# A change to a kernel

A Trainium2 kernel in raw Bass. Each change is traced through the code before it is run; then its result is given, and at the end why.

## The inputs

From the reference program:

~~~python
D_MODEL = 1024
BATCH = 1
SEQ = 512
DEPTH = 4
N_MIXERS = 3
N_A_LAYERS = (DEPTH + 2) // 3
N_B_LAYERS = (DEPTH + 1) // 3
N_C_LAYERS = DEPTH // 3
NORM_EPS = 1e-6
NEG_BIG = -1e30
LB_FLOOR = 1e-30
A_WIDTH = D_MODEL
A_HEAD_DIM = 128
A_HEADS = A_WIDTH // A_HEAD_DIM
A_CHUNK = 64
B_HEAD_DIM = 64
B_HEADS = D_MODEL // B_HEAD_DIM
B_WIDTH = B_HEADS * B_HEAD_DIM
DILATED_GROUPS = ((128, 1), (512, 4), (2048, 16))
B_N_GROUPS = len(DILATED_GROUPS)
ALIBI_MAX_EXP = 8.0
C_WIDTH = D_MODEL
C_CHUNK = 128
C_GROUPS = 8
C_GROUP_DIM = C_WIDTH // C_GROUPS
kernel_name = 'hybrid_hgrn2_dilated_gmlp'
_drawn_inputs = setup_inputs
def setup_inputs(seed: int = 0) -> dict:
    key = jax.random.key(seed)
    ks = jax.random.split(key, 16)
    nrm = jax.random.normal
    f32 = jnp.float32
    return {
        'x': nrm(ks[0], (BATCH, SEQ, D_MODEL), f32),
        'norm_w': 1.0 + 0.02 * nrm(ks[1], (DEPTH, D_MODEL), f32),
        'a_w_in': nrm(ks[2], (N_A_LAYERS, D_MODEL, 4 * A_WIDTH), f32) * D_MODEL ** -0.5,
        'a_lower_bounds': 0.1 * nrm(ks[3], (N_A_LAYERS, A_WIDTH), f32),
        'a_o_norm_w': 1.0 + 0.02 * nrm(ks[4], (N_A_LAYERS, A_HEAD_DIM), f32),
        'a_w_out': nrm(ks[5], (N_A_LAYERS, A_WIDTH, D_MODEL), f32) * A_WIDTH ** -0.5,
        'b_w_in': nrm(ks[6], (N_B_LAYERS, D_MODEL, (3 * B_N_GROUPS + 1) * B_WIDTH), f32) * D_MODEL ** -0.5,
        'b_q_norm_w': 1.0 + 0.02 * nrm(ks[7], (N_B_LAYERS, B_N_GROUPS, B_HEAD_DIM), f32),
        'b_k_norm_w': 1.0 + 0.02 * nrm(ks[8], (N_B_LAYERS, B_N_GROUPS, B_HEAD_DIM), f32),
        'b_w_out': nrm(ks[9], (N_B_LAYERS, B_WIDTH, D_MODEL), f32) * B_WIDTH ** -0.5,
        'c_w_in': nrm(ks[10], (N_C_LAYERS, D_MODEL, 3 * C_WIDTH), f32) * D_MODEL ** -0.5,
        'c_v_norm_w': 1.0 + 0.02 * nrm(ks[11], (N_C_LAYERS, C_WIDTH), f32),
        'c_v_norm_b': 0.02 * nrm(ks[12], (N_C_LAYERS, C_WIDTH), f32),
        'c_w_s': nrm(ks[13], (N_C_LAYERS, C_GROUPS, C_CHUNK, C_CHUNK), f32) * C_CHUNK ** -0.5,
        'c_b_s': 1.0 + 0.1 * nrm(ks[14], (N_C_LAYERS, C_GROUPS, C_CHUNK), f32),
        'c_w_out': nrm(ks[15], (N_C_LAYERS, C_WIDTH, D_MODEL), f32) * C_WIDTH ** -0.5,
    }
def setup_inputs(seed=0):
    import zlib
    import numpy as np
    out = dict(_drawn_inputs(seed))
    spreads = {}
    factors = {'a_lower_bounds': 8.0,
     'a_o_norm_w': 3.845,
     'b_q_norm_w': 8.0,
     'b_k_norm_w': 8.0,
     'c_v_norm_w': 8.0,
     'c_v_norm_b': 8.0}
    for name, (base, spread) in spreads.items():
        noise = np.random.default_rng([zlib.crc32(name.encode()), seed]).standard_normal(out[name].shape)
        drawn = base * np.exp(spread * noise) if base else spread * noise
        out[name] = __import__('jax').numpy.asarray(drawn.astype(out[name].dtype))
    for name, factor in factors.items():
        out[name] = (out[name] * factor).astype(out[name].dtype)
    return out
~~~

## The kernel

This version passes the check below. Parts that the changes do not touch are left out, as marked.

~~~python
from contextlib import ExitStack
import numpy as np
import concourse.bass as bass
from concourse import mybir
F32 = mybir.dt.float32
F32R = mybir.dt.float32r
U8 = mybir.dt.uint8
ALU = mybir.AluOpType
ACT = mybir.ActivationFunctionType
AX = mybir.AxisListType.X
P = 128
D = 1024
S = 512
KT = D // P
TT = S // P
HEADS = D // P
# ... lines 17 to 21 left out
A_PARTS = (1, 0, 2, 3)
# ... lines 23 to 33 left out
WINDOW = 32
WINDOWS = P // WINDOW
VISIT_ENDS = (WINDOWS, 2 * WINDOWS, 3 * WINDOWS, 4 * WINDOWS)
# ... lines 37 to 42 left out
QUAD_MASK = 3 * WINDOW // 2
QUAD_AT = ((1, 0), (0, 192), (1, 192))
MASKS = WINDOW + WINDOW // 2 + QUAD_MASK * (len(QUADS) - 1)
SCRATCH = 15664
SMALL_CONSTANTS = 10
GELU_SCALE = 2 * (2 / np.pi) ** 0.5
# ... lines 49 to 51 left out
V_MOVED = HEADS - 1
O_MOVED = HEADS - 3
B_UNITS = 8
B_BANKS = B_UNITS + 2
V0_BANK, GATE_BANK = 4, 9
# ... lines 57 to 62 stand in the diff
EXPS_AT = (8.5, 16.5, 30, 36)
NORMAL_AT = (10.4, 18, 34, 44.1)
TURN_AT = (15, 23, 40, 49)
# ... lines 66 to 86 left out
def shape_constants():
# ... lines 88 to 90 left out
    s = np.arange(P)[:, None] % WINDOW
    masks = np.zeros((P, MASKS), np.uint8)
    masks[:, :WINDOW] = s == np.arange(WINDOW)
    masks[:, WINDOW:3 * WINDOW // 2] = s == 2 * np.arange(WINDOW // 2)
    at = 3 * WINDOW // 2
    for m in QUADS[:-1]:
        for blocks, back in (((1, 2, 3), 1), ((2, 3), 2), ((3,), 3)):
            t = np.array([h + i * m + u for h in range(0, WINDOW, 4 * m) for i in blocks for u in range(m)])
# ... lines 99 to 101 left out
    before = np.where(j >= i, j - i - P, MASKED)
# ... lines 103 to 111 left out
def build(nc, x, norm_w, a_w_in, a_lower_bounds, a_o_norm_w, a_w_out, b_w_in, b_q_norm_w, b_k_norm_w,
# ... lines 113 to 117 left out
    def sem(name):
        return ctx.enter_context(nc.semaphore(name))
    with ctx:
# ... lines 121 to 135 left out
        vec = sb("vec", [P, 40])
        bound = sb("bound", [P, 5, 2, HEADS])
        with nc.sbuf_tensor("e_op", [P, 2, TT, KT, P], F32R) as e_op:
# ... lines 139 to 144 stand in the diff
            n = int(np.prod(shape))
            assert start + n <= SCRATCH
            v = scratch[:, start:start + n]
            if len(shape) == 2:
                v = v.rearrange("p (a b) -> p a b", a=shape[0])
            if len(shape) == 3:
                v = v.rearrange("p (a b c) -> p a b c", a=shape[0], b=shape[1])
            return v, start + n
        zeros, ones_row = scratch[:, 0:P], scratch[0:1, P:2 * P]
        at = 0
        a_qq, at = carve(at, 6, S)
        a_qq = a_qq.rearrange("p (h x) s -> p h x s", h=2)
        a_q, a_k12 = a_qq[:, :, 0], a_qq[:, :, 2]
        a_k, at = carve(at, 2, S)
        a_t, at = carve(at, 2, 2 * S)
        a_v, at = carve(at, 2, S)
        a_gate, at = carve(at, 2, S)
        a_sig, at = carve(at, 3, S)
        a_vq, at = carve(at, 4, TT, WINDOW)
        a_sd, at = carve(at, TT, P)
        a_st, at = carve(at, 3, P)
        a_sqf, at = carve(at, S)
        a_onf, at = carve(at, S)
        a_sq, a_on = (of.rearrange("p (t c) -> p t c", t=TT) for of in (a_sqf, a_onf))
        a_ss, at = carve(at, 3, TT)
        a_qk, at = carve(at, S + S // 2)
        a_sw, at = carve(at, TT, WINDOW)
        a_ones, at = carve(at, WINDOW)
        a_q1, at = carve(at, 2, S)
        a_q2, at = carve(at, 3, S)
        a_kt = a_q2[:, 1, 0:3 * P].rearrange("p (t c) -> p t c", t=3)
        a_mask = sb("a_mask", [P, MASKS], U8)
        at = 0
        b_qk, at = carve(at, 6, S)
        b_v0, at = carve(at, TT, P)
        b_sg, at = carve(at, S)
        b_g, at = carve(at, 2, S)
        b_lse, _ = carve(at, 2, S)
        b_s0, at = carve(at, 2, 2, 256)
        b_wt, _ = carve(at, 2, S)
        b_s1, at = carve(at, 2, 2, 256)
        b_s = (b_s0, b_s1)
        b_w, b_t = b_wt[:, 0], b_wt[:, 1]
        b_pt, at = carve(at, 2, S)
        b_p = (b_pt, b_qk[:, 0:2], b_pt, b_qk[:, 0:2])
        b_raw, at = carve(at, 3 * TT, 256)
        b_v, at = carve(at, 2, 2 * TT, P)
# ... lines 192 to 197 stand in the diff
        b_m, at = carve(at, 4 * B_SLOTS)
        b_l, at = carve(at, 4 * B_SLOTS)
        b_rl, at = carve(at, 4 * B_SLOTS)
        b_lnl, at = carve(at, 4 * B_SLOTS)
        slope = sb("slope", [P, 48])
        at = 0
        c_v, at = carve(at, TT, D)
        c_base, at = carve(at, HEADS, P)
        c_ones, at = carve(at, P)
        c_ws, at = carve(at, HEADS, P)
        c_wt, at = carve(at, HEADS, P)
        c_bs, at = carve(at, HEADS, P)
        c_sp, at = carve(at, S)
        c_x2, at = carve(at, 2, S)
        c_z, at = carve(at, 2, S)
        c_u, at = carve(at, 2, S)
        c_g, at = carve(at, 2, S)
        c_st, at = carve(at, TT, 12)
        c_mv, at = carve(at, TT, 4)
        causal, at = carve(at, P)
# ... lines 218 to 269 left out
        qf_done = sem("qf_done")
        qk_done = sem("qk_done")
        q_done = sem("q_done")
# ... lines 273 to 278 stand in the diff
        v_landed = sem("v_landed")
        o_turned = sem("o_turned")
        o_stored = sem("o_stored")
# ... lines 282 to 303 left out
        broot_done = sem("broot_done")
        qn_done = sem("qn_done")
        qkT_ready = sem("qkT_ready")
        qkT_done = sem("qkT_done")
        s_ready = sem("s_ready")
# ... lines 309 to 314 left out
        bo_ready = sem("bo_ready")
# ... lines 316 to 328 left out
        brs_done = sem("brs_done")
# ... lines 330 to 359 left out
        def columns(w, col):
            return w[:, bass.ds(col, P)].rearrange("(k p) c -> p k c", p=P)
        def static(v):
            return isinstance(v, int)
        def iterations(body):
            for i in range(HEADS + 2):
                body(*divmod(i, 2), i < HEADS, 1 <= i <= HEADS, i >= 2)
# ... lines 367 to 382 left out
                return (obank, spare)
            return turn
        def q_level(r, side):
# ... lines 386 to 391 stand in the diff
            start = 2 * S - 2 * S // m
            return a_t[:, side, start:start + S // m].rearrange("p (b u) -> p b u", u=u)
        def keys_from(u):
# ... lines 395 to 412 left out
        def _(sp):
            def load(slot, src, n):
                if static(n):
                    if n >= RAW:
                        sp.wait_ge(lo_done, n - (RAW - 1))
                    sp.dma_start(raw[:, slot], src).then_inc(raw_landed[slot], 16)
                else:
                    split = sp.to_reg(n - (RAW - 1))
                    sp.dma_start(raw[:, slot], src).wait_op(lo_done, split, "sem-ge").then_inc(raw_landed[slot], 16)
            def load_columns(n0, w, cols):
                for c, col in enumerate(cols):
                    load((n0 + c) % RAW, columns(w, col), n0 + c)
            def load_first(n, chunks):
                for c in chunks:
                    w, col = ((a_w_in[n // 3], A_PARTS[c] * D) if n % 3 == 0 else
                              (b_w_in[0], B_PARTS[c] * D) if n == 1 else (c_w_in[0], D + c * P))
                    load((IN0[n] + c) % RAW, columns(w, col), IN0[n] + c)
            def move_v(idx, i):
                head = HEADS * idx + i
                sp.wait_ge(v_act, head + 1)
                if head:
                    sp.wait_ge(o_ready, head)
                for q in range(4):
                    of = a_v[q * WINDOW:(q + 1) * WINDOW, i % 2].rearrange("a (w c) -> a w c", w=WINDOWS)
                    sp.dma_start(v_store[:, :, q].rearrange("w a c -> a w c"), of).then_inc(v_stored, 16)
                sp.wait_ge(v_stored, 64 * (i + 1 + (V_MOVED + HEADS) * idx))
                sp.dma_start(a_vq.rearrange("p q t b -> p (q t b)"),
                             v_store.rearrange("w a q c -> (w a) (q c)")).then_inc(v_landed, 16)
            def move_o(idx, i):
                sp.wait_ge(o_turned, i - 1 + O_MOVED * idx)
                for w in range(WINDOWS):
                    of = a_sqf[w * WINDOW:(w + 1) * WINDOW].rearrange("b (q c) -> b q c", q=4)
                    sp.dma_start(o_store[:, :, w].rearrange("q b c -> b q c"), of).then_inc(o_stored, 16)
                sp.wait_ge(o_stored, 64 * (i - 1 + O_MOVED * idx))
                sp.dma_start(a_onf, o_store.rearrange("q b w c -> (q b) (w c)")).then_inc(o_landed, 16)
            def load_a(n, w, w_out):
                idx = n // 3
                for r in range(HEADS + 2):
                    for c, part in enumerate(A_PARTS):
                        if r >= HEADS:
                            load_columns(OUT0[n] + (r - HEADS) * 4 + c, w_out, [((r - HEADS) * 4 + c) * P])
                        elif r or c >= (RAW if n else 2):
                            load_columns(IN0[n] + r * 4 + c, w, [part * D + r * P])
                        if c == 1 and 2 <= r < V_MOVED + 2:
# ... lines 457 to 480 stand in the diff
                            if not static(col):
                                col = sp.snap(col)
                            load(landed(IN0[n], per, j, par, c)[0], columns(w, col), chunk(IN0[n], per, j, par, c))
                iterations(body)
            sp.dma_start(norm_row, norm_w[0:1, :]).then_inc(s_nrow, 16)
            for t in range(TT):
                sp.dma_start(xt[:, t], x[0, t * P:(t + 1) * P, :]).then_inc(s_x[t], 16)
                if t in (1, 2):
                    load(t - 1, columns(a_w_in[0], A_PARTS[t - 1] * D), t - 1)
            for n in range(layers):
                w_out = (a_w_out, b_w_out, c_w_out, a_w_out)[n][n // 3]
                if n:
                    load_first(n, (0, 1))
                    sp.wait_ge(y_lo, KT * n)
                    sp.dma_start(norm_b, norm_w[n:n + 1, :].to_broadcast([P, D])).then_inc(s_normw, 16)
# ... lines 496 to 498 left out
                if n == 1:
                    sp.wait_ge(y_done, KT)
                    sp.dma_start(b_dist, c_negdist).then_inc(s_dist, 16)
                    load_layer(n, b_w_in[0], B_PARTS)
                if n == 2:
                    sp.wait_ge(y_done, 2 * KT)
                    sp.dma_start(causal, c_causal).then_inc(s_cvec, 16)
                    sp.dma_start(c_ws, c_w_s[0].rearrange("g t s -> t g s")).then_inc(s_cvec, 16)
                    sp.dma_start(c_bs, c_b_s[0:1].to_broadcast([P, HEADS, P])).then_inc(s_cvec, 16)
                    load_columns(IN0[n] + RAW, c_w_in[0], [D + c * P for c in range(RAW, C_V_CHUNKS)])
                    load_columns(IN0[n] + C_V_CHUNKS, c_w_in[0],
                                 [part * D + g * P for g in range(HEADS) for part in (0, 2)])
# ... lines 511 to 517 stand in the diff
            for t, cols, units in pieces:
                sp.wait_ge(x_new, (layers - 1) * OUT_UNITS + units)
                sp.dma_start(out[0, t * P:(t + 1) * P, cols], xt[:, t, cols]).then_inc(s_out, 16)
            sp.wait_ge(s_out, 16 * len(pieces))
# ... lines 522 to 577 left out
        def _(pe):
# ... lines 579 to 681 left out
            def tile_unit(t, part):
                cols = slice(part * 256, part * 256 + 256)
                pe.wait_ge(lo_done, IN0[1] + 2 + 2 * part)
# ... lines 685 to 704 left out
            def layer_a(n, idx):
                H0 = HEADS * idx
                def body(j, par, proj, mix, end):
# ... lines 708 to 767 left out
                    def states():
                        pe.wait_ge(kT_done, h + 1)
                        if proj:
                            pe.wait_ge(v_landed, V_MOVES * (i + V_MOVED * idx))
# ... lines 772 to 880 left out
                    for ks in range(len(A_PARTS) * KT):
                        c, k = divmod(ks, KT)
# ... lines 883 to 886 left out
                        elif proj and not (last_proj and c == 3):
# ... lines 888 to 896 left out
            def layer_b(n):
                def body(j, par, proj, mix, end):
# ... lines 899 to 902 left out
                    def turn_qk(b, h=h, later=later):
                        g, part = divmod(b, 2)
                        if b < 6:
                            pe.wait_ge(qn_done, h * 3 + (g + 1))
                        else:
                            pe.wait_ge(v0_turned, h + 1)
                        if b >= 2:
                            pe.wait_ge(qkT_done, h * B_TURNS + (b - 1))
                        elif later:
                            pe.wait_ge((w_copied, w_diff)[b], h)
                        for t in range(TT):
                            of = b_raw[:, g * 4 + t, part * P:(part + 1) * P]
                            last = nc.tensor.transpose(turn[b % 2][:, t * P:(t + 1) * P], of, ident[:])
                        last.then_inc(qkT_ready, 1)
                    def scores(w):
                        stream = w // 2
                        if w % 2 == 0:
                            pe.wait_ge(qkT_done, h * B_TURNS + (6 if stream else 2))
                        if w == 0 and later:
                            pe.wait_ge(s_biased, h * B_SLOTS - 1)
# ... lines 923 to 925 left out
                        if w == 2:
                            pe.wait_ge(s_biased, h * B_SLOTS + 1)
                        if w == 3:
                            pe.wait_ge(pT_act, h * B_SLOTS + 2)
                            pe.wait_ge(pT_dve, h * B_SLOTS + 2)
                        for k in range(2):
# ... lines 932 to 934 left out
                            for g in (1, 2) if stream else (0,):
                                for e in range(2):
# ... lines 937 to 941 left out
                                    last = nc.tensor.matmul(slot_half(slot_banks[w][e], k)[:, to], b_qk[head, 2 * g, tile],
                                                            b_qk[head, 2 * g + 1, keys], start=True, stop=True)
                                    if k == 1 and g != 1:
                                        last.then_inc(s_ready, 1)
                    def turn_p(w):
                        pe.wait_ge(p_done, h * B_SLOTS + (w + 1))
                        if w == 2:
# ... lines 949 to 955 stand in the diff
                                k, key = divmod(at, 2 * P)
                                last = nc.tensor.transpose(turn[e][:, at:at + P], b_s[w % 2][:, k, e, key:key + P], ident[:])
                            last.then_inc(pT_ready, 1)
                    def values(w):
                        stream = w // 2
                        pe.wait_ge(pT_act, h * B_SLOTS + (w + 1))
                        pe.wait_ge(pT_dve, h * B_SLOTS + (w + 1))
                        if w == 0:
                            pe.wait_ge(s_biased, h * B_SLOTS + 2)
                            pe.wait_ge(v0_landed, 64 * (h + 1))
                        for at in range(keys_from(w), 4 * P, P):
                            k, c = divmod(at // P, 2)
# ... lines 968 to 974 left out
                        last.then_inc(bo_ready, 1)
                    def turn_lse():
                        pe.wait_ge(lse_done, h + 1)
                        pe.wait_ge(pT_act, h * B_SLOTS + B_SLOTS)
                        pe.wait_ge(pT_dve, h * B_SLOTS + B_SLOTS)
# ... lines 980 to 984 left out
                    def bank_free(v):
# ... lines 986 to 988 left out
                        elif v == V0_BANK + 2:
                            pe.wait_ge(v0_turned, i + 1)
                        elif v >= 2 or v == 0 and not first:
# ... lines 992 to 1000 left out
                    def second_half(*ks):
                        pe.wait_ge(s_biased, h * B_SLOTS + B_SLOTS)
                        for k in ks:
                            wide(n, k, (2, 3))
                    if mix and not proj:
# ... lines 1006 to 1029 left out
                        values(2)
                        values(3)
                        second_half(4, 5, 6)
# ... lines 1033 to 1039 stand in the diff
                        for w in range(B_SLOTS):
                            steps.setdefault(VALUES_AT[w // 2], []).append(lambda w=w: values(w))
                            steps.setdefault(TURN_AT[w] + (w == 0), []).append(lambda w=w: turn_p(w))
# ... lines 1043 to 1051 left out
                    for ks in range(begin, B_BANKS * KT):
                        v, k = divmod(ks, KT)
                        if proj:
# ... lines 1055 to 1073 left out
                            elif v == B_BANKS - 1 and static(i) and i == HEADS - 1:
# ... lines 1075 to 1128 left out
            for n in range(layers):
# ... lines 1130 to 1132 left out
                elif n == 1:
# ... lines 1134 to 1138 left out
        def _(act):
            def split_hi(slot, landed_at, ring, n):
                act.wait_ge(raw_landed[slot], landed_at)
                nc.scalar.activation(w_hi[:, ring], raw[:, slot], ACT.Copy).then_inc(hi_done, 1)
# ... lines 1143 to 1169 left out
            def first_norm():
# ... lines 1171 to 1175 left out
                for half in range(2):
                    if half == 0:
                        act.wait_ge(nrow_spread, 2)
                    nc.scalar.activation(norm_b[:, half * S:(half + 1) * S], (obank, spare)[half][:],
                                         ACT.Copy).then_inc(nrow_copied, 1)
# ... lines 1181 to 1203 left out
            def set_hi(t):
# ... lines 1205 to 1207 left out
                nc.scalar.activation(spread(op_hi, t), gathered(e_hi, t), ACT.Copy).then_inc(op_hi_set, 1)
            def h_hi_part(n, t, half):
                act.wait_ge(xT_done, 8 * n + 2 * t + half + 1)
                nc.scalar.activation(h_part(hi_bufs, n, t, half), turned_part(n, t, half),
                                     ACT.Copy).then_inc(h_hi, 1)
# ... lines 1213 to 1215 left out
            def split_y(n, k):
                act.wait_ge(y_done, KT * n + k + 1)
                nc.scalar.activation(op_hi[:, k], y[:, k], ACT.Copy).then_inc(y_hi, 1)
# ... lines 1219 to 1223 left out
            def layer_a(n, idx):
                H0, A0, per = HEADS * idx, ACC0[n], len(A_PARTS)
                def body(j, par, proj, mix, end):
# ... lines 1227 to 1240 left out
                    def v_out():
                        act.wait_ge(vT_ready, idx + 1)
                        act.wait_ge(o_ready, h)
                        nc.scalar.activation(a_vq.rearrange("p q t b -> p t q b"),
                                             turn[0][:].rearrange("p (t q b) -> p t q b", t=TT, q=4),
                                             ACT.Copy).then_inc(vT_done, 1)
                    def k_out():
# ... lines 1248 to 1250 left out
                        nc.scalar.activation(a_kt, spare[:, 0:3 * P].rearrange("p (t c) -> p t c", t=3),
                                             ACT.Copy).then_inc(kT_done, 1)
                    def root(of):
# ... lines 1254 to 1256 left out
                        nc.scalar.activation(a_ss[:, 1], a_ss[:, 0], ACT.Sqrt, scale=1.0 / P,
                                             bias=eps[:]).then_inc(oroot_done, 1)
                    def spread_windows():
                        act.wait_ge(sd_done, h * KEPT + KEPT)
                        for w in range(WINDOWS):
                            of = slice(w * WINDOW, (w + 1) * WINDOW)
                            last = nc.scalar.activation(a_sd[of, :, of], a_sw[of], ACT.Copy)
                        last.then_inc(sd_spread, 1)
                    def keep_blocks():
# ... lines 1266 to 1269 left out
                        for group, tiles, w, at in ((0, slice(0, 2), 0, 0), (1, slice(2, 4), 0, 0), (2, slice(0, 3), 1, 0),
                                                    (3, slice(3, 4), 1, 0), (3, slice(0, 4), 2, 64)):
                            wide, count = (3 - w) * WINDOW, tiles.stop - tiles.start
                            at += QUAD_AT[-1][1]
                            of = score[1][group * WINDOW:(group + 1) * WINDOW, at:at + count * wide]
                            last = nc.scalar.activation(a_sd[w * WINDOW:(w + 1) * WINDOW, tiles, (w + 1) * WINDOW:],
                                                        of.rearrange("p (t c) -> p t c", t=count), ACT.Copy)
# ... lines 1277 to 1287 left out
                    if proj:
# ... lines 1289 to 1301 left out
                        nc.scalar.activation(a_sig[:, 2], acc[0][:], ACT.Sigmoid, scale=-1.0).then_inc(f_act, 1)
# ... lines 1303 to 1325 left out
                    if last_proj:
                        act.wait_ge(acc_ready, i * 4 + (A0 + 3))
                        act.wait_ge(v_landed, V_MOVES * (i - 1 + V_MOVED * idx))
                        nc.scalar.activation(a_v[:, par], acc[0][:], ACT.Copy).then_inc(v_act, 1)
# ... lines 1330 to 1341 left out
            def layer_b(n):
                B0, per = ACC0[n], len(B_PARTS)
                def body(j, par, proj, mix, end):
                    i = j * 2 + par
                    h = i - 1
# ... lines 1347 to 1353 stand in the diff
                                act.wait_ge(bo_ready, h * B_SLOTS)
                        g, part = divmod(b, 2)
                        col = 18 + 3 * part + g
                        of, to = turn[b % 2][:], b_qk[:, b]
                        if g < 2 and static(h) and h == 0:
                            of, to = by_tile(turn[b % 2]), (tile_token, tile_residue)[g](to)
                        elif g == 0:
                            of, to = by_residue(turn[b % 2]), by_token(to)
                        nc.scalar.activation(to, of, ACT.Copy, scale=vec[:, col:col + 1]).then_inc(qkT_done, 1)
                    def exps(w, units):
                        act.wait_ge(m_done, h * B_SLOTS + (w + 1))
                        if later:
                            act.wait_ge(l_done, h * B_SLOTS + (w + 1 - B_SLOTS))
# ... lines 1367 to 1372 left out
                    def p_out(w):
                        act.wait_ge(pT_ready, h * 8 + (2 * w + 1))
                        if w > 1 or w == 0 and later:
                            act.wait_ge(bo_ready, h * B_SLOTS + w - 1)
                        first = keys_from(w)
                        nc.scalar.activation(b_p[w][:, 0, first:], turn[0][:, first:], ACT.Copy).then_inc(pT_act, 1)
# ... lines 1379 to 1383 left out
                    def weight_copy():
# ... lines 1385 to 1387 left out
                        nc.scalar.activation(b_w, turn[0][:], ACT.Copy).then_inc(w_copied, 1)
                    def weight():
                        act.wait_ge(w_diff, h + 1)
                        nc.scalar.activation(b_w, b_w, ACT.Sigmoid, scale=-1.0).then_inc(w_sig, 1)
                    def dilated_out():
                        act.wait_ge(bo_ready, h * B_SLOTS + B_SLOTS)
                        if later:
                            act.wait_ge(mg_add, h)
                        nc.scalar.activation(by_token(b_t), by_residue(spare), ACT.Copy).then_inc(t_copied, 1)
# ... lines 1397 to 1401 left out
                    def unit(u):
# ... lines 1403 to 1408 left out
                        else:
                            nc.scalar.activation(b_sq[:, 0:256], bank[:, 0:256], ACT.Square)
                            if u == TT and not (static(i) and i < 2):
                                act.wait_ge(bo_ready, i * B_SLOTS - B_SLOTS)
                            to = b_v[:, par].rearrange("p (g t) c -> p g t c", g=2)[:, :, u - TT]
                            last = nc.scalar.activation(to, bank[:, 256:512].rearrange("p (g c) -> p g c", g=2), ACT.Copy)
                        last.then_inc(u_act, 1)
                    def gate():
# ... lines 1417 to 1419 left out
                        nc.scalar.activation(by_token(b_g[:, par]), by_residue(acc[1]), ACT.Copy).then_inc(bgate_done, 1)
                    def roots(units=B_UNITS, of=slice(0, 3 * TT * 4)):
                        act.wait_ge(u_dve, i * B_UNITS + units)
                        if not (static(i) and i == 0):
                            act.wait_ge(qn_done, i * 3)
                        nc.scalar.activation(b_rs[:, of], b_ss[:, of], ACT.Sqrt, scale=1.0 / 64,
                                             bias=eps[:]).then_inc(broot_done, 1)
# ... lines 1427 to 1433 left out
                    if mix and not proj:
                        both = (0, 1)
                        qk_out(2)
                        qk_out(3)
                        freed_y(4)
                        exps(0, both)
                        qk_out(4)
                        qk_out(5)
# ... lines 1442 to 1466 left out
                    if proj:
# ... lines 1468 to 1478 left out
                        plan.append((72.1, lambda: next_chunk(2)))
                        plan.append((73.6, lambda: next_chunk(3)))
# ... lines 1481 to 1494 stand in the diff
                        plan.append((46, log_sums))
                        plan.append((58, weight_copy))
# ... lines 1497 to 1499 left out
                    if static(i) and i == HEADS - 1:
                        plan.append((75, lambda: qk_out(0, i, True)))
                        plan.append((78, lambda: qk_out(1, i, True)))
# ... lines 1503 to 1507 left out
            def layer_c(n):
                C0 = ACC0[n]
                def weights_out():
                    act.wait_ge(cwT_ready, 1)
                    for half in range(2):
                        last = nc.scalar.activation(c_wt[:, half * 4:half * 4 + 4],
                                                    turn[half][:].rearrange("p (g c) -> p g c", g=4), ACT.Copy)
                    last.then_inc(cwT_done, 1)
                def gelu(u, bank, width):
# ... lines 1517 to 1520 left out
                    nc.scalar.activation(c_z[:, u % 2, 0:width], c_z[:, u % 2, 0:width], ACT.Sigmoid,
                                         scale=GELU_SCALE).then_inc(sig_done, 1)
# ... lines 1523 to 1526 left out
                for u in range(2 * TT):
# ... lines 1528 to 1531 left out
                    elif u in (TT, TT + 1):
# ... lines 1533 to 1563 left out
            for n in range(layers):
# ... lines 1565 to 1568 left out
                elif n == 1:
# ... lines 1570 to 1575 left out
        def _(dve):
# ... lines 1577 to 1586 left out
            def scale(n, t):
# ... lines 1588 to 1601 left out
            def first_norm():
                scale(0, 0)
                scale(0, 1)
# ... lines 1605 to 1607 left out
                scale(0, 2)
# ... lines 1609 to 1659 left out
            def bounds():
# ... lines 1661 to 1666 left out
                nc.vector.tensor_copy(vec[:], spare[:, 0:40]).then_inc(vec_step, 1)
# ... lines 1668 to 1685 left out
            def layer_a(n, idx):
# ... lines 1687 to 1691 left out
                def body(j, par, proj, mix, end):
# ... lines 1693 to 1728 left out
                    def turn_v():
                        dve.wait_ge(acc_ready, i * 4 + (A0 + 3))
                        if i > 1:
                            dve.wait_ge(v_landed, V_MOVES * (i - 1 + V_MOVED * idx))
                        nc.vector.transpose(a_v[:, par].rearrange("p (w t b) -> p t w b", w=WINDOWS, t=TT),
                                            acc[0][:].rearrange("p (t w b) -> p t w b", t=TT, w=WINDOWS)).then_inc(v_act, 1)
# ... lines 1735 to 1830 left out
                    def into_y():
                        if i - 2 < O_MOVED:
                            dve.wait_ge(o_landed, V_MOVES * (i - 1 + O_MOVED * idx))
                            for w in range(WINDOWS):
# ... lines 1835 to 1837 left out
                                last = nc.vector.scalar_tensor_tensor(to, of, vec[:, 16 + idx:17 + idx], gates,
# ... lines 1839 to 1842 left out
                        nc.vector.scalar_tensor_tensor(y[:, i - 2], turn[1][:], vec[:, 16 + idx:17 + idx],
# ... lines 1844 to 1846 left out
                    def keep(*which):
                        for n in which:
# ... lines 1849 to 1852 left out
                            elif n == 1:
# ... lines 1854 to 1942 left out
            def layer_b(n):
                B0 = ACC0[n]
                dve.wait_ge(s_dist, 16)
                def body(j, par, proj, mix, end):
# ... lines 1947 to 1949 left out
                    later = not static(h) or h > 0
                    def unit(u):
                        bank = acc[UNIT_BANK[u] % 2]
# ... lines 1953 to 1966 stand in the diff
                                                    AX, ALU.add).then_inc(u_dve, 1)
                        else:
                            nc.vector.tensor_reduce(b_ss[:, 32 + 4 * t:36 + 4 * t],
                                                    b_sq[:, 0:256].rearrange("p (c d) -> p c d", c=4),
                                                    AX, ALU.add).then_inc(u_dve, 1)
                    def turn_v0():
# ... lines 1973 to 1985 stand in the diff
                            nc.vector.tensor_tensor(q, q, r, ALU.mult).then_inc(qn_done, 1)
                    def bias(w):
# ... lines 1988 to 1991 left out
                        for e in range(2):
                            dve.wait_ge(s_ready, h * 8 + (2 * w + e + 1))
# ... lines 1994 to 2008 left out
                    def peak(w):
                        of = b_s[w % 2]
                        dve.wait_ge(s_biased, h * B_SLOTS + (w + 1))
# ... lines 2012 to 2018 left out
                    def normalise(w):
# ... lines 2020 to 2022 left out
                        dve.wait_ge(l_done, h * B_SLOTS + (w + 1))
# ... lines 2024 to 2033 left out
                    def p_out(w):
                        dve.wait_ge(pT_ready, h * 8 + (2 * w + 2))
                        if w > 1 or w == 0 and later:
                            dve.wait_ge(bo_ready, h * B_SLOTS + w - 1)
                        first = keys_from(w)
                        nc.vector.tensor_copy(b_p[w][:, 1, first:], turn[1][:, first:]).then_inc(pT_dve, 1)
                    def log_weights():
                        dve.wait_ge(lnl_done, h + 1)
                        dve.wait_ge(m_done, h * B_SLOTS + B_SLOTS)
# ... lines 2043 to 2054 left out
                    def merge_subtract():
                        dve.wait_ge(bo_ready, h * B_SLOTS + 2)
# ... lines 2057 to 2100 left out
                    if proj:
# ... lines 2102 to 2104 left out
                            plan.append((at, lambda c=c: split_lo_chunk(IN0[n], len(B_PARTS), j, par, c, b_ring)))
                        plan.append((40.2, turn_v0))
                        if static(i) and i == 0:
# ... lines 2108 to 2123 stand in the diff
                    if mix:
                        for w in range(B_SLOTS):
                            plan.append((BIAS_AT[w], lambda w=w: bias(w)))
# ... lines 2127 to 2140 left out
            def layer_c(n):
# ... lines 2142 to 2145 left out
                def bases():
                    dve.wait_ge(c_sums_ready, 1)
                    for g in range(HEADS):
                        last = nc.vector.scalar_tensor_tensor(c_base[:, g], turn[g // 4][:, g % 4 * P:(g % 4 + 1) * P],
                                                              vec[:, 32 + g:33 + g], c_bs[:, g], ALU.mult, ALU.add)
# ... lines 2151 to 2178 left out
                def gated(g):
# ... lines 2180 to 2182 left out
                    nc.vector.scalar_tensor_tensor(c_sp.rearrange("p (t c) -> p t c", t=TT),
                                                   ps[2 + g % 4][:].rearrange("p (t c) -> p t c", t=TT),
                                                   vec[:, 24 + g:25 + g],
# ... lines 2186 to 2193 left out
                for u in range(2 * TT):
                    q, t = divmod(u, TT)
# ... lines 2196 to 2271 left out
~~~

## The check

Each version is built for the chip and then run in the instruction-level simulator with its race detector on. The run must end, and the outputs must be finite and agree with the reference within bounds. A version can fail by a data race, a semaphore race, a deadlock, NaN or inf, wrong values, a read of memory that it has not written, or a refusal by the build. The simulator fills memory that was never written with NaN and refuses most reads of bytes that still belong to an earlier tile.

## Change 1, to the kernel above

~~~diff
--- before.py
+++ after.py
@@ -57,6 +57,7 @@
 UNIT_BANK = (0, 1, 2, 3, 5, 6, 7, 8)
 B_TURNS = 6
 QK_TURNS = (0, 1, 2, 3, 5, 6)
+MOVED_AT = (21, 21.1)
 B_SLOTS = 4
 SCORES_AT = (4, 26)
 BIAS_AT = (4.5, 9.0, 26.5, 26.7)
@@ -139,6 +140,8 @@
             e_hi, e_lo = e_op[:, 0], e_op[:, 1]
         scratch = sb("scratch", [P, SCRATCH])
         o_store = nc.dram_tensor("o_store", (4, WINDOW, WINDOWS, P), F32, kind="Internal").ap()
+        qk_store = [nc.dram_tensor(f"qk_store{b}", (WINDOW, 4 * TT, WINDOWS, WINDOW), F32, kind="Internal").ap()
+                    for b in range(4)]
         b_store = nc.dram_tensor("b_store", (WINDOW, WINDOWS * TT, 4, WINDOW), F32, kind="Internal").ap()
         v_store = nc.dram_tensor("v_store", (WINDOWS, WINDOW, 4, P), F32, kind="Internal").ap()
         def carve(start, *shape):
@@ -192,6 +195,7 @@
         b_sq, at = carve(at, S)
         b_dist, at = carve(at, 4 * P)
         b_vt, at = carve(at, S)
+        b_ut, at = carve(at, S)
         b_d = b_lse[:, 0]
         b_ss, at = carve(at, 3 * TT * 4)
         b_rs, at = carve(at, 3 * TT * 4)
@@ -273,6 +277,9 @@
         gate_done = sem("gate_done")
         vT_ready = sem("vT_ready")
         vT_done = sem("vT_done")
+        qk_turned = sem("qk_turned")
+        qk_stored = [sem(f"qk_stored{b}") for b in range(2, B_TURNS)]
+        qk_landed = [sem(f"qk_landed{b}") for b in range(2, B_TURNS)]
         v0_turned = sem("v0_turned")
         v0_landed = sem("v0_landed")
         v_stored = sem("v_stored")
@@ -386,6 +393,14 @@
             return (a_qq[:, side], a_q1, a_q2)[r]
         def k_level(r, side):
             return (a_k[:, side], a_k12[:, 0], a_k12[:, 1])[r]
+        def moved_qk(h):
+            return 0 < h < HEADS - 1
+        def qk_moves(h):
+            return 64 * (min(h, HEADS - 1) - 1) if h else 0
+        def qk_turns(h):
+            return B_TURNS + 2 * (h - 1) if h else 0
+        def root_steps(i):
+            return 2 * i - 1 if i else 0
         def v_tile(t):
             return a_vq[:, :, t]
         def totals(side, m, u):
@@ -457,24 +472,51 @@
                             move_v(idx, r - 2)
                         if c == 2 and 3 <= r < 3 + O_MOVED:
                             move_o(idx, r - 1)
-            def move_v0(i):
+            def store_v0(i):
                 sp.wait_ge(v0_turned, i + 1)
-                if i:
-                    sp.wait_ge(bo_ready, i * B_SLOTS - 2)
                 for q in range(4):
                     of = b_vt[q * WINDOW:(q + 1) * WINDOW].rearrange("a (x b) -> a x b", x=WINDOWS * TT)
                     sp.dma_start(b_store[:, :, q], of).then_inc(v_stored, 16)
+            def fetch_v0(i):
+                if i:
+                    sp.wait_ge(bo_ready, i * B_SLOTS - 2)
                 sp.wait_ge(v_stored, 64 * (V_MOVED + i + 1))
                 for w in range(WINDOWS):
                     sp.dma_start(b_v0[w * WINDOW:(w + 1) * WINDOW].rearrange("a t c -> a (t c)"),
                                  b_store[:, w * TT:(w + 1) * TT].rearrange("a t q b -> a (t q b)")).then_inc(v0_landed, 16)
+            def store_qk(h, b):
+                sp.wait_ge(qk_turned, 4 * (h - 1) + b - 1)
+                for w in range(WINDOWS):
+                    of = (b_ut, b_vt)[b % 2][w * WINDOW:(w + 1) * WINDOW].rearrange("b (x a) -> b x a", x=4 * TT)
+                    sp.dma_start(qk_store[b - 2][:, :, w], of).then_inc(qk_stored[b - 2], 16)
+            def fetch_qk(h, b):
+                if b == 2:
+                    sp.wait_ge(s_ready, h * 8)
+                sp.wait_ge(qk_stored[b - 2], qk_moves(h) + 64)
+                for q in range(4):
+                    sp.dma_start(b_qk[q * WINDOW:(q + 1) * WINDOW, b],
+                                 qk_store[b - 2][:, q * TT:(q + 1) * TT].rearrange("b t w a -> b (t w a)")).then_inc(qk_landed[b - 2], 16)
             def load_layer(n, w, parts):
                 per = len(parts)
                 def body(j, par, proj, mix, end):
                     if proj:
                         for c, part in enumerate(parts):
-                            if c == 3 and j * 2 + par:
-                                move_v0(j * 2 + par - 1)
+                            h = j * 2 + par - 1
+                            if c == 3 and h >= 0:
+                                store_v0(h)
+                                if moved_qk(h):
+                                    store_qk(h, 2)
+                                fetch_v0(h)
+                                if moved_qk(h):
+                                    fetch_qk(h, 2)
+                            if c == 5 and moved_qk(h):
+                                store_qk(h, 3)
+                                fetch_qk(h, 3)
+                            if c == 8 and moved_qk(h):
+                                store_qk(h, 4)
+                                store_qk(h, 5)
+                                fetch_qk(h, 4)
+                                fetch_qk(h, 5)
                             if static(j) and j == 0 and par == 0 and c < (RAW if n else 2):
                                 continue
                             col = j * (2 * P) + (part * D + par * P)
@@ -511,7 +553,8 @@
                 if n % 3:
                     load_columns(OUT0[n], w_out, [c * P for c in range(3)])
                     if n == 1:
-                        move_v0(HEADS - 1)
+                        store_v0(HEADS - 1)
+                        fetch_v0(HEADS - 1)
                     load_columns(OUT0[n] + 3, w_out, [c * P for c in range(3, OUT_CHUNKS)])
             pieces = [(t, slice(0, D), FINAL[t]) for t in range(TT - 1)]
             pieces += [(TT - 1, slice(0, 768), FINAL[-1]), (TT - 1, slice(768, D), FINAL[-1] + 1)]
@@ -949,7 +992,7 @@
                             pe.wait_ge(s_biased, h * B_SLOTS + B_SLOTS)
                         for e in range(2):
                             if w == 0:
-                                pe.wait_ge(qkT_done, h * B_TURNS + B_TURNS)
+                                pe.wait_ge(qkT_done, h * B_TURNS + (2 if moved_qk(h) else B_TURNS))
                             else:
                                 pe.wait_ge((pT_act, pT_dve)[e], h * B_SLOTS + w)
                             for at in range(keys_from(w), 4 * P, P):
@@ -1033,7 +1076,7 @@
                         return
                     steps = {}
                     if mix:
-                        for b in range(B_TURNS):
+                        for b in range(2 if moved_qk(h) else B_TURNS):
                             steps.setdefault(QK_TURNS[b], []).append(lambda b=b: turn_qk(b))
                         for w in range(B_SLOTS):
                             steps.setdefault(SCORES_AT[w // 2], []).append(lambda w=w: scores(w))
@@ -1347,7 +1390,13 @@
                     later = not static(h) or h > 0
                     prev = 1 - par
                     def qk_out(b, h=h, later=later):
-                        act.wait_ge(qkT_ready, h * B_TURNS + (b + 1))
+                        if moved_qk(h) and b >= 2:
+                            act.wait_ge(qk_landed[b - 2], qk_moves(h) + 64)
+                            col = 18 + 3 * (b % 2) + b // 2
+                            nc.scalar.activation(b_qk[:, b], b_qk[:, b], ACT.Copy,
+                                                 scale=vec[:, col:col + 1]).then_inc(qkT_done, 1)
+                            return
+                        act.wait_ge(qkT_ready, qk_turns(h) + (b + 1))
                         if later:
                             act.wait_ge(s_ready, h * 8)
                             if b < 2:
@@ -1481,14 +1530,15 @@
                         for u in range(B_UNITS):
                             plan.append((8 * UNIT_BANK[u] + 8, lambda u=u: unit(u)))
                         plan.append((80, gate))
-                        if static(i) and i == HEADS - 1:
+                        if i:
                             plan.append((40.1, lambda: roots(TT, slice(0, 32))))
                             plan.append((73.5, lambda: roots(B_UNITS, slice(32, 48))))
                         else:
                             plan.append((73.7, roots))
                     if mix:
                         for b in range(B_TURNS):
-                            plan.append((QK_TURNS[b] + 1, lambda b=b: qk_out(b)))
+                            late = moved_qk(h) and b >= 4
+                            plan.append((MOVED_AT[b - 4] if late else QK_TURNS[b] + 1, lambda b=b: qk_out(b)))
                         for w in range(B_SLOTS):
                             plan.append((EXPS_AT[w], lambda w=w: exps(w, (0, 1))))
                             plan.append((TURN_AT[w] + 0.8, lambda w=w: p_out(w)))
@@ -1953,14 +2003,14 @@
                         t = u % TT
                         dve.wait_ge(u_act, i * B_UNITS + (u + 1))
                         if mix and t == 0:
-                            dve.wait_ge(qkT_ready, h * B_TURNS + (4 if u < TT else 6))
+                            dve.wait_ge(qkT_ready, qk_turns(h) + (2 if moved_qk(h) else 4 if u < TT else 6))
                         if u < TT:
                             nc.vector.tensor_copy(b_raw[:, 0:2 * TT].rearrange("p (g t) c -> p g t c", g=2)[:, :, t],
                                                   bank[:].rearrange("p (g c) -> p g c", g=2))
                         else:
                             nc.vector.tensor_copy(b_raw[:, 2 * TT + t], bank[:, 0:256])
                         if u == 0 and not (static(i) and i == 0):
-                            dve.wait_ge(broot_done, i)
+                            dve.wait_ge(broot_done, root_steps(i))
                         if u < TT:
                             to = b_ss[:, 0:32].rearrange("p (g t c) -> p g t c", g=2, t=TT)[:, :, t]
                             nc.vector.tensor_reduce(to, b_sq.rearrange("p (g c d) -> p g c d", g=2, c=4),
@@ -1973,13 +2023,28 @@
                         dve.wait_ge(acc_ready, i * B_BANKS + (B0 + V0_BANK + 1))
                         if i:
                             dve.wait_ge(v_stored, 64 * (V_MOVED + i))
+                        if i > 1:
+                            dve.wait_ge(qk_stored[3], qk_moves(i))
                         nc.vector.transpose(b_vt.rearrange("p (w t b) -> p t w b", w=WINDOWS, t=TT),
                                             acc[0][:].rearrange("p (r a) -> p a r", r=DIL[1])).then_inc(v0_turned, 1)
+                    def move_qk(b):
+                        g, part = divmod(b, 2)
+                        dve.wait_ge(qn_done, i * 3 + g + 1)
+                        if b == 3:
+                            dve.wait_ge(v_stored, 64 * (V_MOVED + i + 1))
+                        elif b == 2:
+                            if i > 1:
+                                dve.wait_ge(qk_stored[2], qk_moves(i))
+                        else:
+                            dve.wait_ge(qk_stored[b - 4], qk_moves(i) + 64)
+                        nc.vector.transpose((b_ut, b_vt)[part].rearrange("p (q t a) -> p t q a", q=4, t=TT),
+                                            b_raw[:, g * 4:g * 4 + 4, part * P:(part + 1) * P].rearrange(
+                                                "p t (q b) -> p t q b", q=4)).then_inc(qk_turned, 1)
                     def invert(at=0, of=slice(0, 3 * TT * 4)):
-                        dve.wait_ge(broot_done, i + 1 + at)
+                        dve.wait_ge(broot_done, root_steps(i) + 1 + at)
                         nc.vector.reciprocal(b_rs[:, of], b_rs[:, of]).then_inc(brs_done, 1)
                     def norm_qk(groups=(0, 1, 2), at=0):
-                        dve.wait_ge(brs_done, i + 1 + at)
+                        dve.wait_ge(brs_done, root_steps(i) + 1 + at)
                         for g in groups:
                             q = b_raw[:, g * 4:g * 4 + 4].rearrange("p t (c d) -> p (t c) d", c=4)
                             r = b_rs[:, g * 16:g * 16 + 16].unsqueeze(2).to_broadcast([P, 16, 64])
@@ -2108,16 +2173,21 @@
                             for t in (2, 3):
                                 plan.append((6.8 + t, lambda t=t: set_lo(t)))
                         after = ((0, 48.0), (1, 53.0), (2, 73.0), (3, 74.2))
-                        if static(i) and i == HEADS - 1:
+                        if i:
                             plan.append((41, lambda: invert(0, slice(0, 32))))
                             plan.append((41.1, lambda: norm_qk((0, 1))))
                             plan.append((74.0, lambda: invert(1, slice(32, 48))))
                             plan.append((74.5, lambda: norm_qk((2,), 1)))
+                        else:
+                            plan.append((74.5, invert))
+                            plan.append((74.6, norm_qk))
+                        if moved_qk(i):
+                            for b, at in ((2, 41.2), (3, 49.5), (4, 75.0), (5, 75.1)):
+                                plan.append((at, lambda b=b: move_qk(b)))
+                        if static(i) and i == HEADS - 1:
                             for c, at in after:
                                 plan.append((at, lambda c=c: split_lo_out(n, c)))
                         else:
-                            plan.append((74.5, invert))
-                            plan.append((74.6, norm_qk))
                             nj = j if par == 0 else j + 1
                             for c, at in after:
                                 plan.append((at, lambda c=c: split_lo_chunk(IN0[n], len(B_PARTS), nj, 1 - par, c, b_ring)))
~~~

### Trace

1. The diff in order.
 - `MOVED_AT` gives late ACT times.
 - Four DRAM tensors `qk_store{b}` of (32,16,4,32) are added.
 - `b_ut` [P,512] is carved after `b_vt`.
 - Semaphores: `qk_turned`, four `qk_stored`, four `qk_landed`.
 - Helpers: `moved_qk`, `qk_moves`, `qk_turns`, `root_steps`.
 - SP: `move_v0` is split into store and fetch; `store_qk` and `fetch_qk` run at c = 3, 5, 8.
 - PE: `turn_p(0)` has a lower `qkT_done` wait, and only two turns for moved heads.
 - ACT: `qk_out` scales `b_qk[:, b]` in place; roots are split for every i > 0.
 - DVE: `unit` waits change, `turn_v0` gains a wait, `move_qk` is added, and invert/norm are split for i > 0.

2. Space. B carve: 3072 + 512 + 512 + 1024 = 5120. Then `b_s0` 6144, `b_s1` 7168, `b_pt` 8192, `b_raw` 11264, `b_v` 13312, `b_sq` 13824, `b_dist` 14336, `b_vt` 14848, `b_ut` 15360. `b_ss` and `b_rs` reach 15456, and four 16s reach 15520. The assert asks for at most 15664, so it holds. Layer A's `a_q2` spans 14124 to 15660 and overlaps `b_ut` and `b_ss`. Layer B's first projection needs the normalised output of all layer 0 heads, which follows their reads of `a_q2`. Layer C's carve ends at 13120.

3. Is the layout right? `move_qk` puts raw[tile t, token 32w+a, channel 32q+b] into `b_ut[32w+b, 128q+32t+a]`, because the DVE transposes 32×32 blocks, as the Trainium skill's VectorE page says. `store_qk` writes row b, x = 4q+t, window w, element a. `fetch_qk` for q reads x in 4q..4q+3 as (t w a), so `b_qk[32q+b, 128t+32w+a]` receives it. That is plain token order. In the PE path, g = 1 and g = 2 at h > 0 copy `turn` straight to `b_qk[:, b]`, the same order; only g = 0 or h = 0 is permuted, and those are not moved. The scale column `18 + 3 * (b % 2) + b // 2` equals `18 + 3*part + g`. Values agree.

4. Counts. `moved_qk` holds for h = 1..6. `qk_moves`: h=1 → 0, h=2 → 64, h=7 → 384, which is six earlier moves. `qk_turns`: 0, 6, 8, ..., h=7 → 18 = 6 + 6·2. `qkT_done` still rises by 6 per head, since the in-place ACT path also increments it, so `scores` and head 7's `h*B_TURNS` waits stay right. The call `qk_out(0, i, True)` at i = 7 waits for 19, head 7's first turn. `root_steps`: i=1 → 1, i=2 → 3, i=7 → 13, one root for head 0 and two thereafter. `qk_turned` gets 4 per moved head; `4*(h-1)+b-1` gives 1..4 at h = 1.

5. Is `b_raw` overwritten too soon? At i = 2, u = 0, DVE waits for `qk_turns(1)+2` = 8, so PE has read group 0. The moved groups were read by the DVE's own transposes at 75.1 or earlier in its previous body, and the later copies are behind DVE's waits for stores that SP issued after `qk_turned`: `qk_stored[1]` in `move_qk(5)` covers group 1, `qk_stored[3]` in `turn_v0` covers group 2. At i = 1 the wait is 4 or 6, as before. Norm then move is a same-engine read after write, closed by `dve.wait_ge(qn_done, i * 3 + g + 1)`.

6. Staging buffers. `b_vt` is used by v0, b=3, b=5, then the next v0. b=3 waits for `v_stored` 64·(7+i+1). b=5 waits for `qk_stored[1]` at this head's 64. The next v0 waits for `qk_stored[3]` at `qk_moves(i)`. `b_ut` alternates 2 and 4: b=4 waits for `qk_stored[0]`, and the next b=2 waits for `qk_stored[2]`. Each semaphore has only its own four DMAs per head, and the full 64 is awaited. As the DMA page of the Trainium skill requires, no partial count is used.

7. Could a DRAM store for head h overtake head h-1's fetch? ACT's `qk_out(2)`, `(3)` for h-1 wait for landing at steps 3 and 4 of body h. The ACT root at 40.1 follows, then invert, norm, `move_qk(2)`, `qk_turned` and the SP store. That chain orders b=2 and b=3. For b=4,5 the landing waits are at 21 and 21.1, before the root at 73.5, norm and the moves at 75.

8. Overwrite of `b_qk[:, 2:6]`: `fetch_qk(h,2)` waits for `s_ready >= 8h`, all score matmuls of head h-1. The other fetches follow on the same SP stream. `b_p` aliases only slots 0 and 1. ACT scales after `qk_landed` reaches 64 more, and `scores(2)` waits for all six.

9. Deadlock question one: `move_qk(3)` at 49.5 of body h waits for `store_v0(h)`, issued after loads c = 0..2 of body h+1. With local chunk numbers, load 12 waits for lo_done 13-RAW, while the split at 48.0 has already given 11. `RAW if n else 2` suggests RAW above 2; even RAW = 2 suffices. `move_qk(5)` at 75.1 waits for the store at c = 5, behind load 14, which asks for 15-RAW; 14 are done by 74.2. No cycle.

10. Question two: ACT's `next_chunk(3)` at 73.6 needs SP past c = 3, which needs v0 turned (40.2), b=2 turned (41.2), `s_ready` (scores at 26) and `bo_ready` h·4-2, the last already required there before. All are earlier steps. `qk_out(3)` at 4 needs SP at c = 5, asking for lo_done of 5-RAW of that body, when 4 exist.

11. Question three: `qk_out(4)` at 21 needs SP at c = 8, behind load 7, so chunk 7-RAW must be split. Those split times are left out. Chunks 0..3 are split in the previous body, so RAW of 4 closes it and a smaller RAW depends on chunk 4 or 5 being early. No printed line shows a cycle. `turn_v0` at 40.2 depends on the same point, later.

12. `turn_p(0)` now waits for `h*6+2`. Its wait guards the two `turn` banks; with only turns 0 and 1 there, ACT's two copies free them. Splitting the roots writes disjoint slices of `b_rs`. The root at 73.5 waits for all eight units, which must precede the 74.0 invert; head 7 already ran in that order.

13. Weighing: no counter, layout or reuse is found wrong. The riskiest new access is SP's DMA into `b_qk[:, b]` while PE may still read it, closed by `sp.wait_ge(s_ready, h * 8)`. The residual risk is a stall through the unseen split times at step 21. The forecast is a pass.

Verdict before the run: it passes the check (chance of passing: 80 in 100).

### Result

The version passed the check. It also gave the right result on a Trainium2 chip.

## Why change 1 passed

A near version failed with a semaphore race:

~~~text
SemaphoreRace: SP (I-336) waits for semaphore $155 qk_stored >= 192, which can be met by SP (I-326) (incremented it to 144), SP (I-327) (incremented it to 160), SP (I-328) (incremented it to 176), SP (I-329) (incremented it to 192) and also by SP (I-331) (incremented it to 208), SP (I-332) (incremented it to 224), SP (I-333) (incremented it to 240), SP (I-334) (incremented it to 256): on hardware the wait may pass after either.
~~~

From that version to this one (the hunks that bear on the fault; 2 others are left out):

~~~diff
--- before.py
+++ after.py
@@ -279,6 +279,6 @@
         vT_done = sem("vT_done")
         qk_turned = sem("qk_turned")
-        qk_stored = sem("qk_stored")
-        qk_landed = sem("qk_landed")
+        qk_stored = [sem(f"qk_stored{b}") for b in range(2, B_TURNS)]
+        qk_landed = [sem(f"qk_landed{b}") for b in range(2, B_TURNS)]
         v0_turned = sem("v0_turned")
         v0_landed = sem("v0_landed")
@@ -397,5 +397,5 @@
             return 0 < h < HEADS - 1
         def qk_moves(h):
-            return 64 * 4 * (min(h, HEADS - 1) - 1) if h else 0
+            return 64 * (min(h, HEADS - 1) - 1) if h else 0
         def qk_turns(h):
             return B_TURNS + 2 * (h - 1) if h else 0
@@ -489,12 +489,12 @@
                 for w in range(WINDOWS):
                     of = (b_ut, b_vt)[b % 2][w * WINDOW:(w + 1) * WINDOW].rearrange("b (x a) -> b x a", x=4 * TT)
-                    sp.dma_start(qk_store[b - 2][:, :, w], of).then_inc(qk_stored, 16)
+                    sp.dma_start(qk_store[b - 2][:, :, w], of).then_inc(qk_stored[b - 2], 16)
             def fetch_qk(h, b):
                 if b == 2:
                     sp.wait_ge(s_ready, h * 8)
-                sp.wait_ge(qk_stored, qk_moves(h) + 64 * (b - 1))
+                sp.wait_ge(qk_stored[b - 2], qk_moves(h) + 64)
                 for q in range(4):
                     sp.dma_start(b_qk[q * WINDOW:(q + 1) * WINDOW, b],
-                                 qk_store[b - 2][:, q * TT:(q + 1) * TT].rearrange("b t w a -> b (t w a)")).then_inc(qk_landed, 16)
+                                 qk_store[b - 2][:, q * TT:(q + 1) * TT].rearrange("b t w a -> b (t w a)")).then_inc(qk_landed[b - 2], 16)
             def load_layer(n, w, parts):
                 per = len(parts)
@@ -1392,5 +1392,5 @@
                     def qk_out(b, h=h, later=later):
                         if moved_qk(h) and b >= 2:
-                            act.wait_ge(qk_landed, qk_moves(h) + 64 * (b - 1))
+                            act.wait_ge(qk_landed[b - 2], qk_moves(h) + 64)
                             col = 18 + 3 * (b % 2) + b // 2
                             nc.scalar.activation(b_qk[:, b], b_qk[:, b], ACT.Copy,
~~~

The weakest place is SP's block at `c == 8`. It issues `store_qk(h, 4)` and `store_qk(h, 5)` back to back, eight DMAs, and only then `fetch_qk(h, 4)`.

In the near version all of them raised one `qk_stored`. For h = 1 the fetch of b = 4 waited for 0 + 64·3 = 192. The message shows I-326 to I-329 lifting the count from 128 to 192 and I-331 to I-334 lifting it to 256. By the order of the code these are likely the stores of b = 4 and b = 5, with I-336 the wait of `fetch_qk(1, 4)`.

The Trainium skill's DMA page gives the rule: each engine's +1 lands separately, and two DMAs in flight on one semaphore can fill each other's count. The fetch could then read rows of `qk_store[2]` not yet written.

Here the increment goes to `qk_stored[b - 2]` and the wait is `sp.wait_ge(qk_stored[b - 2], qk_moves(h) + 64)`. Only the four stores of that b can meet it. Head h + 1's stores of that b come after this wait on the same SP stream. `qk_landed[b - 2]` separates the back-to-back fetches of b = 4 and b = 5 for ACT in the same way; a version with only that one shared is not run.

The trace in hindsight. The forecast was right. Step 6 decided it: each semaphore has "only its own four DMAs per head", and the full 64 is awaited. It applied this to the reuse of `b_ut` and `b_vt` and did not single out the two stores issued before one fetch. Step 7 covered the reuse of the DRAM stores across heads.

In step 13, "step 21" is the plan time 21 of `MOVED_AT`, in the sense in which step 7 says "steps 3 and 4 of body h"; its doubt is the one that step 11 raises.

Step 11 rested on left-out split times and on the unprinted value of `RAW`. The pass settles that no stall occurs there, on the chip run too. Step 12 also leaned on DVE unit times that are not printed.

To carry over. When a change issues several DMA groups before the wait for the first of them, check that no later group raises the same semaphore unless it is ordered after the first group's increments, since a cumulative count does not say which group landed.
